# A change to a kernel

A Trainium2 kernel in Tile. Each change is traced through the code before it is run; then its result is given, and at the end why.

## The inputs

From the reference program:

~~~python
D_MODEL = 1024
BATCH = 1
SEQ = 1024
DEPTH = 2
HEAD_DIM = 64
D_MIX = D_MODEL
HA = (D_MIX // 2) // (2 * HEAD_DIM)
HB = (D_MIX // 4) // HEAD_DIM
HC = (D_MIX // 4) // HEAD_DIM
WA = HA * 2 * HEAD_DIM
WB = HB * HEAD_DIM
WC = HC * HEAD_DIM
ROT_DIM = HEAD_DIM // 4
ROPE_THETA = 500000.0
Q_BLOCK = 128
LN_EPS = 1e-5
SUBLN_EPS = 1e-5
DEEPNORM_ALPHA = (2 * DEPTH) ** 0.25
DEEPNORM_BETA = (8 * DEPTH) ** -0.25
SPLIT_SIZES = (WA, WA, WA, WA, WB, WB, WB, HB, WB, WC, WC, WC, WC)
VALUE_SEGMENTS = (2, 6, 11)
D_IN = sum(SPLIT_SIZES)
SPLIT_POINTS = tuple(int(v) for v in np.cumsum(SPLIT_SIZES)[:-1])
kernel_name = 'hybrid_diff_fox_stickbreak_heads'
_drawn_inputs = setup_inputs
def setup_inputs(seed: int = 0) -> dict:
    key = jax.random.key(seed)
    ks = jax.random.split(key, 13)
    x = jax.random.normal(ks[0], (BATCH, SEQ, D_MODEL), jnp.float32)
    ln_in_g = 1.0 + 0.02 * jax.random.normal(ks[1], (D_MODEL,), jnp.float32)
    ln_in_b = 0.02 * jax.random.normal(ks[2], (D_MODEL,), jnp.float32)
    col_scale = jnp.concatenate([
        jnp.full((n,), DEEPNORM_BETA if i in VALUE_SEGMENTS else 1.0, jnp.float32)
        for i, n in enumerate(SPLIT_SIZES)])
    w_in = (jax.random.normal(ks[3], (DEPTH, D_MODEL, D_IN), jnp.float32)
            * (D_MODEL ** -0.5) * col_scale)
    b_forget = 1.0 + 0.1 * jax.random.normal(ks[4], (DEPTH, HB), jnp.float32)
    lambda_q1 = 0.1 * jax.random.normal(ks[5], (DEPTH, HEAD_DIM), jnp.float32)
    lambda_k1 = 0.1 * jax.random.normal(ks[6], (DEPTH, HEAD_DIM), jnp.float32)
    lambda_q2 = 0.1 * jax.random.normal(ks[7], (DEPTH, HEAD_DIM), jnp.float32)
    lambda_k2 = 0.1 * jax.random.normal(ks[8], (DEPTH, HEAD_DIM), jnp.float32)
    subln_g = 1.0 + 0.02 * jax.random.normal(ks[9], (DEPTH, 2 * HEAD_DIM), jnp.float32)
    w_out = (jax.random.normal(ks[10], (DEPTH, D_MIX, D_MODEL), jnp.float32)
             * (D_MIX ** -0.5) * DEEPNORM_BETA)
    ln_g = 1.0 + 0.02 * jax.random.normal(ks[11], (DEPTH, D_MODEL), jnp.float32)
    ln_b = 0.02 * jax.random.normal(ks[12], (DEPTH, D_MODEL), jnp.float32)
    return {'x': x, 'ln_in_g': ln_in_g, 'ln_in_b': ln_in_b, 'w_in': w_in,
            'b_forget': b_forget, 'lambda_q1': lambda_q1, 'lambda_k1': lambda_k1,
            'lambda_q2': lambda_q2, 'lambda_k2': lambda_k2, 'subln_g': subln_g,
            'w_out': w_out, 'ln_g': ln_g, 'ln_b': ln_b}
def setup_inputs(seed=0):
    import zlib
    import numpy as np
    out = dict(_drawn_inputs(seed))
    spreads = {}
    factors = {'b_forget': 64.0,
     'lambda_q1': 5.308,
     'lambda_q2': 3.882,
     'lambda_k2': 5.603,
     'subln_g': 8.0}
    for name, (base, spread) in spreads.items():
        noise = np.random.default_rng([zlib.crc32(name.encode()), seed]).standard_normal(out[name].shape)
        drawn = base * np.exp(spread * noise) if base else spread * noise
        out[name] = __import__('jax').numpy.asarray(drawn.astype(out[name].dtype))
    for name, factor in factors.items():
        out[name] = (out[name] * factor).astype(out[name].dtype)
    return out
~~~

## The kernel

This version passes the check below.

~~~python
import math
from contextlib import ExitStack
import concourse.bass as bass
import concourse.tile as tile
from concourse import mybir
from concourse._compat import with_exitstack
F32 = mybir.dt.float32
F32R = mybir.dt.float32r
AF = mybir.ActivationFunctionType
ALU = mybir.AluOpType
PSUM = bass.MemoryType.PSUM
DRAM = bass.MemoryType.DRAM
P = 128
D = 1024
S = 1024
NB = S // P
NK = D // P
DEPTH = 2
HALF = 512
EPS = 1e-5
ALPHA = (2 * DEPTH) ** 0.25
QSCALE = 0.125
AQ, AK, AV, AG = 0, 512, 1024, 1536
BQ, BK, BV, BF, BG = 2048, 2304, 2560, 2816, 2820
CQ, CK, CV, CG = 3076, 3332, 3588, 3844
def f32(ap):
    return ap.bitcast(F32)
def row_pieces(n):
    cut = {640: 384, 768: 384, 896: 512, 1024: 512}.get(n, n)
    return [(0, cut)] + ([(cut, n)] if cut < n else [])
@with_exitstack
def tile_trunk(ctx, tc, x, ln_in_g, ln_in_b, w_in, b_forget, lambda_q1, lambda_k1, lambda_q2,
               lambda_k2, subln_g, w_out, ln_g, ln_b, c_ident, c_mask, c_tri, c_rope, out):
    nc = tc.nc
    const = ctx.enter_context(tc.tile_pool(name="const", bufs=1))
    sb = ctx.enter_context(tc.tile_pool(name="sb", bufs=1))
    tiny = ctx.enter_context(tc.tile_pool(name="tiny", bufs=3))
    ps = ctx.enter_context(tc.tile_pool(name="ps", bufs=1, space=PSUM))
    dr = ctx.enter_context(tc.tile_pool(name="dr", bufs=1, space=DRAM))
    bufs = {"hT": 4, "K": 4, "Q1": 8, "Q2": 4, "e": 4, "wT": 2, "v": 2, "praw": 2, "y": 2, "gate": 1,
            "ou": 2, "wraw": 3, "whi": 5, "wlo": 5, "xy": 1, "yp": 1, "cs": 1}
    pbufs = {"acc": 2, "S": 4, "T": 2}
    def big(tag, name, shape=(P, S), dt=F32):
        return sb.tile(list(shape), dt, tag=tag, name=name, bufs=bufs[tag])
    def bank(tag, name, shape=(P, HALF)):
        return ps.tile(list(shape), F32, tag=tag, name=name, bufs=pbufs[tag])
    ident = const.tile([P, P], F32, name="ident")
    mask = const.tile([P, D + P], F32, name="mask")
    mhalf = const.tile([P, 4], F32, name="mhalf")
    h_dram = [dr.tile([S, D], F32, name=f"h_dram{l}") for l in range(DEPTH)]
    y_dram = [dr.tile([D, S], F32, name=f"y_dram{l}") for l in range(DEPTH)]
    c_dram = [dr.tile([NB * 4, P], F32, name=f"c_dram{l}") for l in range(DEPTH)]
    def load_gb(g_row, b_row, key):
        gt, bt = big("praw", f"lng_{key}"), big("praw", f"lnb_{key}")
        nc.sync.dma_start(gt, g_row.partition_broadcast(P))
        nc.sync.dma_start(bt, b_row.partition_broadcast(P))
        return gt, bt
    def norm_block(r, gt, bt, key, on_act=False):
        mv = tiny.tile([P, 2], F32, tag="mv", name=f"mv_{key}")
        if on_act:
            junk = big("Q1", f"junk_{key}", (P, HALF))
            sm = tiny.tile([P, 4], F32, tag="sm", name=f"sm_{key}")
            for a in range(2):
                nc.scalar.activation(junk, r[:, a * HALF:(a + 1) * HALF], AF.Copy, accum_out=sm[:, a:a + 1])
            nc.vector.tensor_scalar(mv[:, 0:1], sm[:, 0:1], sm[:, 1:2], 1.0 / D, ALU.add, ALU.mult)
            nc.vector.tensor_scalar(mv[:, 1:2], mv[:, 0:1], -1.0, None, ALU.mult)
            for a in range(2):
                nc.scalar.activation(junk, r[:, a * HALF:(a + 1) * HALF], AF.Square, bias=mv[:, 1:2],
                                     accum_out=sm[:, 2 + a:3 + a])
            nc.vector.tensor_tensor(mv[:, 1:2], sm[:, 2:3], sm[:, 3:4], ALU.add)
            nc.vector.tensor_scalar(mv[:, 1:2], mv[:, 1:2], 1.0 / D, None, ALU.mult)
        else:
            st = tiny.tile([P, 2, 6], F32, tag="st", name=f"st_{key}")
            for a in range(2):
                nc.vector.bn_stats(st[:, a, :], r[:, a * HALF:(a + 1) * HALF])
            nc.vector.bn_aggr(mv, st)
        rs = tiny.tile([P, 1], F32, tag="rs", name=f"rs_{key}")
        nc.gpsimd.tensor_scalar(rs, mv[:, 1:2], EPS, None, ALU.add)
        nc.gpsimd.tensor_tensor(rs, rs, mhalf[:, 0:1], ALU.pow)
        nc.vector.scalar_tensor_tensor(r, r, mv[:, 0:1], gt, ALU.subtract, ALU.mult)
        nc.vector.scalar_tensor_tensor(r, r, rs, bt, ALU.mult, ALU.add)
        return r
    def new_ht(key):
        return [[big("hT", f"hT_{key}_{a}_{b}", (P, NK, HALF), F32R) for b in range(2)] for a in range(2)]
    def spread(h, blk, hts, key):
        half, c = divmod(blk, 4)
        hi, lo = hts[half]
        cols = slice(c * P, (c + 1) * P)
        for n in range(2):
            t = bank("T", f"ht_ps_{key}_{n}")
            for k in range(4):
                m = (4 * n + k) * P
                nc.tensor.transpose(out=t[:, k * P:(k + 1) * P], in_=h[:, m:m + P], identity=ident)
            t3 = t.rearrange("p (k s) -> p k s", k=4)
            hs = hi[:, 4 * n:4 * n + 4, cols]
            nc.scalar.copy(hs, t3)
            nc.vector.tensor_tensor(lo[:, 4 * n:4 * n + 4, cols], t3, f32(hs), ALU.subtract)
    def split_w(raw, shape, key, lo_engine=None):
        hi, lo = big("whi", f"whi_{key}", shape, F32R), big("wlo", f"wlo_{key}", shape, F32R)
        nc.scalar.copy(hi, raw)
        (lo_engine or nc.gpsimd).tensor_tensor(lo, raw, f32(hi), ALU.subtract)
        return hi, lo
    def load_w(layer, col, n, key, lo_engine=None):
        kn = 4 if n == P else 2
        res = []
        for k in range(0, NK, kn):
            raw = big("wraw", f"wr_{key}_{k}", (P, kn, n))
            src = w_in[layer, k * P:(k + kn) * P, col:col + n].rearrange("(k p) c -> p k c", p=P)
            nc.sync.dma_start(raw, src)
            hi, lo = split_w(raw, (P, kn, n), f"{key}_{k}", lo_engine)
            res += [(hi[:, j, :], lo[:, j, :]) for j in range(kn)]
        return res
    def proj_cols(hts, w, evac, key):
        for half in range(2):
            hhi, hlo = hts[half]
            acc = bank("acc", f"acc_{key}_{half}")
            for k in range(NK):
                whi, wlo = w[k]
                nc.tensor.matmul(acc, lhsT=whi, rhs=hhi[:, k, :], start=k == 0, stop=False)
                nc.tensor.matmul(acc, lhsT=whi, rhs=hlo[:, k, :], start=False, stop=False)
                nc.tensor.matmul(acc, lhsT=wlo, rhs=hhi[:, k, :], start=False, stop=k == NK - 1)
            evac(half, acc)
    def proj_rows(hts, ws, n, evac, key):
        for blk in range(NB):
            hhi, hlo = hts[blk // 4]
            c = slice((blk % 4) * P, (blk % 4 + 1) * P)
            acc = bank("acc", f"acr_{key}_{blk}")
            for k in range(NK):
                whi, wlo = ws[k]
                nc.tensor.matmul(acc[:, :n], lhsT=hhi[:, k, c], rhs=whi, start=k == 0, stop=False)
                nc.tensor.matmul(acc[:, :n], lhsT=hhi[:, k, c], rhs=wlo, start=False, stop=False)
                nc.tensor.matmul(acc[:, :n], lhsT=hlo[:, k, c], rhs=whi, start=False, stop=k == NK - 1)
            evac(blk, acc)
    def split_rows(src, dst, cols, scale):
        for s in range(2):
            a, b = slice(64 * s, 64 * s + 64), slice(64 - 64 * s, 128 - 64 * s)
            hi = dst[s][a, cols]
            nc.scalar.activation(hi, src[a], AF.Copy, scale=scale)
            if scale == 1.0:
                nc.vector.tensor_tensor(dst[s][b, cols], src[a], f32(hi), ALU.subtract)
            else:
                nc.vector.scalar_tensor_tensor(dst[s][b, cols], src[a], scale, f32(hi), ALU.mult, ALU.subtract)
    def swapped(q1, key):
        res = [[None, None], [None, None]]
        for half in range(2):
            for s in range(2):
                q2 = big("Q2", f"Q2_{key}_{s}_{half}", (P, HALF), F32R)
                nc.sync.dma_start(f32(q2)[0:64], f32(q1[s][half])[64:128])
                nc.sync.dma_start(f32(q2)[64:128], f32(q1[s][half])[0:64])
                res[s][half] = q2
        return res
    def proj_gate(layer, hts, col, y, key):
        w = load_w(layer, col, P, f"g{key}")
        def evac(half, acc):
            cs = slice(half * HALF, (half + 1) * HALF)
            g = big("gate", f"gate_{key}_{half}", (P, HALF))
            nc.scalar.activation(g, acc, AF.Silu)
            nc.vector.tensor_tensor(y[:, cs], y[:, cs], g, ALU.mult)
        proj_cols(hts, w, evac, f"g{key}")
    def proj_v(layer, hts, col, n, key, fx=None, ws=None):
        v = big("v", f"v_{key}", (P, NB, 256))
        ws = ws or load_w(layer, col, n, f"v{key}")
        def evac(blk, acc):
            nc.vector.tensor_copy(v[:, blk, :], acc[:, :256])
            if fx is not None:
                x_t, bias = fx
                nc.vector.tensor_tensor(x_t[:, blk * 4:blk * 4 + 4], acc[:, 256:260], bias, ALU.add)
        proj_rows(hts, ws, n, evac, f"v{key}")
        return v
    def proj_heads(layer, hts, col, is_q, key, rope=None):
        scale = QSCALE if is_q else 1.0
        res = [[None, None], [None, None]] if is_q else [None, None]
        raw = big("praw", f"praw_{key}") if rope is not None else None
        def dest(half):
            if is_q:
                for s in range(2):
                    res[s][half] = big("Q1", f"Q1_{key}_{s}_{half}", (P, HALF), F32R)
                return [res[s][half] for s in range(2)], slice(0, HALF)
            if half == 0:
                for s in range(2):
                    res[s] = big("K", f"K_{key}_{s}", (P, S), F32R)
            return res, slice(half * HALF, (half + 1) * HALF)
        def evac(half, acc):
            if rope is None:
                d, cs = dest(half)
                split_rows(acc, d, cs, scale)
                return
            hs = slice(half * HALF, (half + 1) * HALF)
            nc.scalar.activation(raw[:, hs], acc, AF.Copy, scale=scale)
            xy, yp = big("xy", f"xy_{key}_{half}", (64, HALF)), big("yp", f"yp_{key}_{half}", (32, HALF))
            for s in range(2):
                r0 = 64 * s
                nc.sync.dma_start(xy[16 * s:16 * s + 16], raw[r0:r0 + 16, hs])
                nc.sync.dma_start(xy[32 + 16 * s:32 + 16 * s + 8], raw[r0 + 8:r0 + 16, hs])
                nc.sync.dma_start(xy[32 + 16 * s + 8:32 + 16 * s + 16], raw[r0:r0 + 8, hs])
            nc.gpsimd.tensor_tensor(xy, xy, rope[:, hs], ALU.mult)
            nc.sync.dma_start(yp, xy[32:64])
            nc.gpsimd.tensor_tensor(xy[0:32], xy[0:32], yp, ALU.add)
            for s in range(2):
                nc.sync.dma_start(raw[64 * s:64 * s + 16, hs], xy[16 * s:16 * s + 16])
            d, cs = dest(half)
            split_rows(raw[:, hs], d, cs, 1.0)
        proj_cols(hts, load_w(layer, col, P, key), evac, key)
        return res
    def scores(i, kst, q1, q2, key):
        half, rows = i // 4, slice((i % 4) * P, (i % 4 + 1) * P)
        res = []
        for a, b in row_pieces((i + 1) * P):
            sc = bank("S", f"S_{key}_{a}")
            nc.tensor.matmul(sc[:, :b - a], lhsT=q1[half][:, rows], rhs=kst[:, a:b], start=True, stop=False)
            nc.tensor.matmul(sc[:, :b - a], lhsT=q2[half][:, rows], rhs=kst[:, a:b], start=False, stop=True)
            res.append((a, b, sc[:, :b - a]))
        return res
    def neg_max(pieces, other, e, key):
        lowest = 3.0e38
        for a, b, sc in pieces:
            nm = tiny.tile([P, 1], F32, tag="nm", name=f"nm_{key}_{a}", bufs=6)
            nc.vector.tensor_tensor_reduce(e[:, a:b], sc, other[:, a:b], -1.0, lowest, ALU.add, ALU.min, nm)
            lowest = nm
        return lowest
    def transposed(w, i, key):
        n = (i + 1) * P
        wt = big("wT", f"wT_{key}")
        for a in range(0, n, HALF):
            m = min(HALF, n - a)
            t = bank("T", f"T_{key}_{a}")
            for c in range(0, m, P):
                nc.tensor.transpose(out=t[:, c:c + P], in_=w[:, a + c:a + c + P], identity=ident)
            if a == 0:
                nc.scalar.copy(wt[:, a:a + m], t[:, :m])
            else:
                nc.vector.tensor_copy(wt[:, a:a + m], t[:, :m])
        return wt
    def attn_a(layer, head, kst, q1, q2, v, vcol, y, nlam, sg):
        key = f"A{layer}{head}"
        z1 = tiny.tile([P, NB], F32, tag="z1", name=f"z1_{key}", bufs=2)
        ss = tiny.tile([P, NB], F32, tag="ss", name=f"ss_{key}", bufs=2)
        ou, tails = None, []
        def tail(i, ou):
            cs = slice(i - 3, i + 1)
            rs = tiny.tile([P, 4], F32, tag="rsa", name=f"rsa_{key}_{i}", bufs=2)
            nc.vector.scalar_tensor_tensor(rs, z1[:, cs], EPS, z1[:, cs], ALU.mult, ALU.mult)
            nc.vector.tensor_tensor(rs, rs, ss[:, cs], ALU.add)
            nc.gpsimd.tensor_tensor(rs, rs, mhalf, ALU.pow)
            t = bank("T", f"To_{key}_{i}")
            for b in range(4):
                nc.vector.tensor_scalar(ou[:, b, :], ou[:, b, :], rs[:, b:b + 1], None, ALU.mult)
                nc.tensor.transpose(out=t[:, b * P:(b + 1) * P], in_=ou[:, b, :], identity=ident)
            nc.vector.tensor_scalar(y[:, (i - 3) * P:(i + 1) * P], t, sg, None, ALU.mult)
        for i in range(NB):
            n = (i + 1) * P
            es = []
            for s in range(2):
                k2 = f"{key}_{i}_{s}"
                sc = scores(i, kst[s], q1[s], q2[s], k2)
                e = big("e", f"e_{k2}")
                nm = neg_max(sc, mask[:, D + P - n:], e, k2)
                if s == 0:
                    z = z1[:, i:i + 1]
                else:
                    z = tiny.tile([P, 1], F32, tag="z2", name=f"z2_{k2}")
                nc.scalar.activation(e[:, :n], e[:, :n], AF.Exp, bias=nm, scale=-1.0, accum_out=z)
                es.append(e)
            c = tiny.tile([P, 1], F32, tag="c", name=f"c_{key}_{i}")
            nc.vector.reciprocal(c, z)
            nc.vector.scalar_tensor_tensor(c, c, nlam, z1[:, i:i + 1], ALU.mult, ALU.mult)
            w = es[0]
            nc.vector.scalar_tensor_tensor(w[:, :n], es[1][:, :n], c, w[:, :n], ALU.mult, ALU.add)
            wt = transposed(w, i, f"{key}_{i}")
            o = bank("T", f"O_{key}_{i}")
            for j in range(i + 1):
                nc.tensor.matmul(o[:, :P], lhsT=wt[:, j * P:(j + 1) * P], rhs=v[:, j, vcol:vcol + P],
                                 start=j == 0, stop=j == i)
            if i % 4 == 0:
                ou = big("ou", f"ou_{key}_{i}", (P, 4, P))
            nc.vector.tensor_copy(ou[:, i % 4, :], o[:, :P])
            nc.scalar.activation(es[1][:, :P], ou[:, i % 4, :], AF.Square, scale=P ** -0.5, accum_out=ss[:, i:i + 1])
            if i % 4 == 3:
                tails.append((i, ou))
            if i == 5:
                tail(*tails.pop())
        return lambda: tail(*tails.pop())
    def attn_pair(layer, kind, pair, kst, q1, q2, v, y, negc=None):
        key = f"{kind}{layer}{pair}"
        for i in (range(NB) if kind == "C" else range(NB - 1, -1, -1)):
            n = (i + 1) * P
            wts = []
            for s in range(2):
                k2 = f"{key}_{i}_{s}"
                sc = scores(i, kst[s], q1[s], q2[s], k2)
                if kind == "B":
                    diag = negc[s][:, n - P:n]
                    nc.gpsimd.tensor_tensor(diag, diag, mask[:, D:], ALU.add)
                    w = big("e", f"e_{k2}")
                    nm = neg_max(sc, negc[s], w, k2)
                    z = tiny.tile([P, 1], F32, tag="z2", name=f"z2_{k2}")
                    nc.scalar.activation(w[:, :n], w[:, :n], AF.Exp, bias=nm, scale=-1.0, accum_out=z)
                    nc.vector.reciprocal(z, z)
                    nc.vector.tensor_scalar(w[:, :n], w[:, :n], z, None, ALU.mult)
                else:
                    f, w = big("e", f"f_{k2}"), big("e", f"s_{k2}")
                    for a, b, p in sc:
                        nc.scalar.activation(f[:, a:b], p, AF.Sigmoid, scale=-1.0)
                        nc.scalar.activation(w[:, a:b], p, AF.Sigmoid)
                    fr = f[:, :n][:, ::-1]
                    nc.vector.tensor_tensor_scan(fr, fr, mask[:, :n], 0.0, ALU.mult, ALU.max)
                    nc.gpsimd.memset(w[:, n - 1:n], 0.0)
                    nc.vector.tensor_tensor(w[:, :n - 1], w[:, :n - 1], f[:, 1:n], ALU.mult)
                wts.append(transposed(w, i, k2))
            o = bank("T", f"O_{key}_{i}")
            for j in range(i + 1):
                for s in range(2):
                    vc = (2 * pair + s) * 64
                    nc.tensor.matmul(o[64 * s:64 * s + 64, :P], lhsT=v[:, j, vc:vc + 64],
                                     rhs=wts[s][:, j * P:(j + 1) * P], start=j == 0, stop=j == i)
            nc.vector.tensor_copy(y[:, i * P:(i + 1) * P], o[:, :P])
    def layer_scalars(layer):
        lam_init = 0.8 - 0.6 * math.exp(-0.3 * layer)
        ex = []
        for n, (a, b) in enumerate(((lambda_q1, lambda_k1), (lambda_q2, lambda_k2))):
            lt = big("ou", f"lt_{layer}{n}", (P, 2, 64))
            nc.sync.dma_start(lt[:, 0, :], a[layer].partition_broadcast(P))
            nc.sync.dma_start(lt[:, 1, :], b[layer].partition_broadcast(P))
            d = tiny.tile([P, 1], F32, tag="ld", name=f"ld_{layer}{n}", bufs=2)
            nc.vector.tensor_tensor_reduce(lt[:, 0, :], lt[:, 0, :], lt[:, 1, :], 1.0, 0.0, ALU.mult, ALU.add, d)
            nc.scalar.activation(d, d, AF.Exp)
            ex.append(d)
        nlam = tiny.tile([P, 1], F32, tag="nlam", name=f"nlam_{layer}", bufs=2)
        nc.vector.scalar_tensor_tensor(nlam, ex[1], -lam_init, ex[0], ALU.add, ALU.subtract)
        sg = tiny.tile([P, 1], F32, tag="sg", name=f"sg_{layer}", bufs=2)
        nc.sync.dma_start(sg, subln_g[layer].unsqueeze(1))
        nc.vector.tensor_scalar(sg, sg, 1.0 - lam_init, None, ALU.mult)
        bias = tiny.tile([P, 4], F32, tag="bf", name=f"bf_{layer}", bufs=2)
        nc.sync.dma_start(bias, b_forget[layer].partition_broadcast(P))
        return nlam, sg, bias
    def forget(layer, xt):
        n = NB * 4
        def t(nm):
            return tiny.tile([P, n], F32, tag=f"fg{nm}", name=f"fg{nm}_{layer}", bufs=1)
        a, u, w, d = t("a"), t("u"), t("w"), t("d")
        tri = big("ou", f"tri_{layer}", (P, 2, P))
        nc.sync.dma_start(tri, c_tri)
        nc.vector.scalar_tensor_tensor(a, xt, -1.0, xt, ALU.mult, ALU.max)
        nc.scalar.activation(u, a, AF.Exp, scale=-1.0)
        nc.vector.tensor_scalar(w, u, 1.0, None, ALU.add)
        nc.vector.scalar_tensor_tensor(d, w, -1.0, u, ALU.add, ALU.subtract)
        nc.vector.reciprocal(a, w)
        nc.vector.tensor_tensor(d, d, a, ALU.mult)
        nc.scalar.activation(w, w, AF.Ln)
        nc.vector.tensor_tensor(w, w, d, ALU.subtract)
        nc.vector.scalar_tensor_tensor(xt, xt, 0.0, w, ALU.min, ALU.subtract)
        c = bank("T", f"cps_{layer}")
        nc.tensor.matmul(c[:, :n], lhsT=tri[:, 0, :], rhs=xt, start=True, stop=False)
        for b in range(1, NB):
            nc.tensor.matmul(c[:, 4 * b:n], lhsT=tri[:, 1, :], rhs=xt[:, :n - 4 * b], start=False, stop=b == NB - 1)
        nc.vector.tensor_scalar(u, c[:, :n], -1.0, None, ALU.mult)
        ct = bank("T", f"ctp_{layer}")
        nc.tensor.transpose(out=ct[:n, :P], in_=u, identity=ident)
        cs = big("ou", f"cs_{layer}", (n, P))
        nc.vector.tensor_copy(cs, ct[:n, :P])
        nc.sync.dma_start(c_dram[layer], cs)
        negc = []
        cv = c_dram[layer].rearrange("(b h) s -> h b s", h=4)
        pair = big("v", f"negc_{layer}", (P, 2, NB, P))
        for hh, m in enumerate((big("cs", f"negc_{layer}0", (P, NB, P)), big("praw", f"negc_{layer}1", (P, NB, P)),
                                pair[:, 0], pair[:, 1])):
            nc.sync.dma_start(m, cv[hh].partition_broadcast(P))
            negc.append(m.rearrange("p b s -> p (b s)"))
        return negc
    OUT_ORDER = (6, 7, 0, 1, 2, 3, 4, 5)
    def load_wout(layer):
        halves = []
        def take(tag):
            name = f"wo_{layer}_{len(halves)}"
            size = {"K": 2, "v": 4, "cs": 2}.get(tag, 1)
            t = big(tag, name, (P, size, HALF), F32R)
            halves.extend(t[:, m, :] for m in range(size))
        for tag, count in (("K", 2), ("Q1", 4), ("xy", 1), ("yp", 1), ("cs", 1), ("Q1", 4), ("Q2", 4), ("K", 2), ("v", 2)):
            for _ in range(count):
                take(tag)
        res = {}
        for n, e in enumerate(OUT_ORDER):
            his, los = halves[4 * n:4 * n + 2], halves[4 * n + 2:4 * n + 4]
            for a in range(2):
                raw = big("wraw", f"wor_{layer}_{e}_{a}", (P, HALF))
                nc.sync.dma_start(raw, w_out[layer, e * P:(e + 1) * P, a * HALF:(a + 1) * HALF])
                nc.scalar.copy(his[a], raw)
                nc.vector.tensor_tensor(los[a], raw, f32(his[a]), ALU.subtract)
            res[e] = list(zip(his, los))
        return res
    def out_block(layer, blk, wo, ylast, key):
        rows = slice(blk * P, (blk + 1) * P)
        yhi, ylo = big("e", f"yhi_{key}", (P, NK, P), F32R), big("e", f"ylo_{key}", (P, NK, P), F32R)
        for e0, en in ((0, 4), (4, 1), (6, 2)):
            raw = big("wraw", f"yr_{key}_{e0}", (P, en, P))
            nc.sync.dma_start(raw, y_dram[layer][e0 * P:(e0 + en) * P, rows].rearrange("(k p) s -> p k s", p=P))
            nc.scalar.copy(yhi[:, e0:e0 + en, :], raw)
            nc.gpsimd.tensor_tensor(ylo[:, e0:e0 + en, :], raw, f32(yhi[:, e0:e0 + en, :]), ALU.subtract)
        r = big("y", f"r_{key}")
        nc.sync.dma_start(r, h_dram[layer][rows, :])
        accs = [bank("S", f"aco_{key}_{a}") for a in range(2)]
        for a in range(2):
            cs = slice(a * HALF, (a + 1) * HALF)
            for n, e in enumerate(OUT_ORDER):
                whi, wlo = wo[e][a]
                if e == 5:
                    yh, yl = ylast[0][:, rows], ylast[1][:, rows]
                else:
                    yh, yl = yhi[:, e, :], ylo[:, e, :]
                nc.tensor.matmul(accs[a], lhsT=yh, rhs=whi, start=n == 0, stop=False)
                nc.tensor.matmul(accs[a], lhsT=yh, rhs=wlo, start=False, stop=False)
                nc.tensor.matmul(accs[a], lhsT=yl, rhs=whi, start=False, stop=n == NK - 1)
            nc.vector.scalar_tensor_tensor(r[:, cs], r[:, cs], ALPHA, accs[a], ALU.mult, ALU.add)
        return r
    nc.vector.memset(mhalf, -0.5)
    gt = bt = wv0 = None
    hts = new_ht("0")
    for blk in range(NB):
        r = big("e" if blk < 4 else "K", f"x_{blk}")
        nc.sync.dma_start(r, x[0, blk * P:(blk + 1) * P, :])
        if blk == 0:
            gt, bt = load_gb(ln_in_g, ln_in_b, "in")
            nc.sync.dma_start(ident, c_ident)
            wv0 = load_w(0, CV, 256, "vC00", nc.vector)
        norm_block(r, gt, bt, f"in{blk}", blk % 2 == 1)
        spread(r, blk, hts, f"in{blk}")
        nc.sync.dma_start(h_dram[0][blk * P:(blk + 1) * P, :], r)
    nc.sync.dma_start(mask, c_mask)
    COLS = {"q": {"C": CQ, "A": AQ, "B": BQ}, "k": {"C": CK, "A": AK, "B": BK}, "g": {"C": CG, "A": AG, "B": BG}}
    EBASE = {"A": 0, "B": 4, "C": 6}
    START = ("vC0", "qC0", "kC0")
    FOLLOW = {"C0": ("qC1", "kC1", "qA0"), "C1": ("kA0", "vA0", "gC0", "qA1"), "A0": ("kA1", "gC1", "vA2", "qA2"),
              "A1": ("kA2", "gA0", "qA3"), "A2": ("kA3", "gA1", "vB0"), "A3": ("qB0", "kB0", "gA2"),
              "B0": ("qB1", "kB1", "gA3"), "B1": ("gB0", "gB1")}
    for layer in range(DEPTH):
        got, vs, ys, extra = {}, {}, {}, {}
        def project(step):
            op, kind, n = step[0], step[1], int(step[2])
            u = step[1:]
            key = f"{op}{kind}{layer}{n}"
            if op in "qk":
                got[step] = proj_heads(layer, hts, COLS[op][kind] + P * n, op == "q", key,
                                       extra["rope"] if kind == "A" else None)
            elif op == "v":
                col, width = {"C": (CV, 256), "A": (AV + P * n, 256), "B": (BV, 260)}[kind]
                fx = None
                if kind == "B":
                    xt = tiny.tile([P, NB * 4], F32, tag="fx", name=f"fx_{layer}", bufs=1)
                    fx = (xt, extra["bias"])
                vs[u] = vs[f"{kind}{n + 1}"] = proj_v(layer, hts, col, width, key, fx, wv0 if layer == 0 and kind == "C" else None)
                if kind == "B":
                    extra["negc"] = forget(layer, xt)
            else:
                y = ys.pop(u)
                proj_gate(layer, hts, COLS["g"][kind] + P * n, y, key)
                if u != "B1":
                    e = EBASE[kind] + n
                    nc.sync.dma_start(y_dram[layer][e * P:(e + 1) * P, :], y)
                    return
                extra["ylast"] = yl = (big("wT", f"ylhi_{layer}", (P, S), F32R), big("wT", f"yllo_{layer}", (P, S), F32R))
                for a in range(2):
                    cs = slice(a * HALF, (a + 1) * HALF)
                    nc.scalar.copy(yl[0][:, cs], y[:, cs])
                    nc.vector.tensor_tensor(yl[1][:, cs], y[:, cs], f32(yl[0][:, cs]), ALU.subtract)
        for step in START:
            project(step)
        extra["rope"] = big("cs", f"rope_{layer}", (64, S))
        nc.sync.dma_start(extra["rope"], c_rope)
        nlam, sg, extra["bias"] = layer_scalars(layer)
        for u, steps in FOLLOW.items():
            kind, m = u[0], int(u[1])
            key = f"{kind}{layer}{m}"
            q1, kst = got.pop("q" + u), got.pop("k" + u)
            q2 = swapped(q1, key)
            y = ys[u] = big("y", f"y_{key}")
            if kind == "A":
                rest = attn_a(layer, m, kst, q1, q2, vs[u], (m % 2) * P, y, nlam, sg)
            else:
                attn_pair(layer, kind, m, kst, q1, q2, vs[u], y, extra["negc"][2 * m:2 * m + 2] if kind == "B" else None)
            for n, step in enumerate(steps):
                project(step)
                if kind == "A" and n == 0:
                    rest()
        ylast = extra["ylast"]
        gt, bt = load_gb(ln_g[layer], ln_b[layer], f"l{layer}")
        wo = load_wout(layer)
        last = layer == DEPTH - 1
        nxt = None if last else new_ht(str(layer + 1))
        for blk in range(NB):
            key = f"o{layer}{blk}"
            r = out_block(layer, blk, wo, ylast, key)
            norm_block(r, gt, bt, key)
            rows = slice(blk * P, (blk + 1) * P)
            if last:
                nc.sync.dma_start(out[0, rows, :], r)
            else:
                spread(r, blk, nxt, key)
                nc.sync.dma_start(h_dram[layer + 1][rows, :], r)
        hts = nxt
_INS = ["x", "ln_in_g", "ln_in_b", "w_in", "b_forget", "lambda_q1", "lambda_k1", "lambda_q2",
        "lambda_k2", "subln_g", "w_out", "ln_g", "ln_b"]
def _constants():
    import numpy as np
    ident = np.eye(P, dtype=np.float32)
    qi, ki = np.arange(P)[:, None], np.arange(P)[None, :]
    inv = np.float32(500000.0) ** (-np.arange(0, 16, 2, dtype=np.float32) / np.float32(16))
    ang = (np.arange(S, dtype=np.float32)[:, None] * inv[None, :].astype(np.float32)).astype(np.float32)
    cos, sin = np.cos(ang).T.astype(np.float32), np.sin(ang).T.astype(np.float32)
    return {
        "c_ident": ident,
        "c_mask": np.concatenate([ident[:, ::-1], np.zeros((P, D - P), np.float32),
                                  np.where(ki <= qi, 0.0, -1e30).astype(np.float32)], axis=1),
        "c_tri": np.stack([(qi <= ki).astype(np.float32), np.ones((P, P), np.float32)], axis=1),
        "c_rope": np.concatenate([np.tile(np.concatenate([cos, cos]), (2, 1)),
                                  np.tile(np.concatenate([-sin, sin]), (2, 1))]),
    }
def kernel(**inputs):
    import numpy as np
    import concourse.bacc as bacc
    from concourse.bass_utils import run_bass_kernel_spmd
    nc = bacc.Bacc("TRN2", target_bir_lowering=False, num_devices=1)
    arrays, args = {}, []
    for name, a in [(n, inputs[n]) for n in _INS] + list(_constants().items()):
        a = np.ascontiguousarray(a)
        arrays[f"in_{name}_dram"] = a
        args.append(nc.dram_tensor(f"in_{name}_dram", a.shape, mybir.dt.from_np(a.dtype), kind="ExternalInput").ap())
    args.append(nc.dram_tensor("out_dram", (1, S, D), F32, kind="ExternalOutput").ap())
    with tile.TileContext(nc) as tc:
        tile_trunk(tc, *args)
    r = run_bass_kernel_spmd(nc, [arrays], core_ids=[0])
    return r.results[0]["out_dram"]
~~~

## The check

Each version is built for the chip and then run in the instruction-level simulator with its race detector on. The run must end, and the outputs must be finite and agree with the reference within bounds. A version can fail by a data race, a semaphore race, a deadlock, NaN or inf, wrong values, a read of memory that it has not written, or a refusal by the build. The simulator fills memory that was never written with NaN and refuses most reads of bytes that still belong to an earlier tile. Tile gives a tile its slot at its first write; tiles of one tag take their slots in the order in which the code first writes them, while other ready work may be reordered; a deadlock over slots is found when the kernel is built. The race detector takes semaphore waits and drains, with what follows from them, as order. Queue order serves between TensorE's matmuls and transposes, except in the row-tile case below; on another engine it does not order a compute instruction's write after an earlier compute instruction's read, whatever the distance. It also counts as data races, when nothing orders them, two engines on one PSUM bank and 32-partition quadrant, reads included; two matmuls from different row tiles of one tiling mode into one bank and quadrant; and two Pool instructions in which different Q7 cores both read or both write the same 16 partitions, the cores being counted from each operand's start partition. A wait on an engine's compute instruction covers its earlier compute instructions. Most reads of SBUF or PSUM bytes last written under another tensor's name are refused, padding included.

## Change 1, to the kernel above

~~~diff
--- before.py
+++ after.py
@@ -28,6 +28,8 @@
 def row_pieces(n):
     cut = {640: 384, 768: 384, 896: 512, 1024: 512}.get(n, n)
     return [(0, cut)] + ([(cut, n)] if cut < n else [])
+SCORE_US = [2 * sum(0.0945 if b - a == P else (b - a) / 2370 for a, b in row_pieces((i + 1) * P)) for i in range(NB)]
+LAG = (0, 1, 2, 4)
 @with_exitstack
 def tile_trunk(ctx, tc, x, ln_in_g, ln_in_b, w_in, b_forget, lambda_q1, lambda_k1, lambda_q2,
                lambda_k2, subln_g, w_out, ln_g, ln_b, c_ident, c_mask, c_tri, c_rope, out):
@@ -119,6 +121,7 @@
                 nc.tensor.matmul(acc, lhsT=whi, rhs=hhi[:, k, :], start=k == 0, stop=False)
                 nc.tensor.matmul(acc, lhsT=whi, rhs=hlo[:, k, :], start=False, stop=False)
                 nc.tensor.matmul(acc, lhsT=wlo, rhs=hhi[:, k, :], start=False, stop=k == NK - 1)
+                yield 0.65
             evac(half, acc)
     def proj_rows(hts, ws, n, evac, key):
         for blk in range(NB):
@@ -130,6 +133,7 @@
                 nc.tensor.matmul(acc[:, :n], lhsT=hhi[:, k, c], rhs=whi, start=k == 0, stop=False)
                 nc.tensor.matmul(acc[:, :n], lhsT=hhi[:, k, c], rhs=wlo, start=False, stop=False)
                 nc.tensor.matmul(acc[:, :n], lhsT=hlo[:, k, c], rhs=whi, start=False, stop=k == NK - 1)
+                yield 0.33
             evac(blk, acc)
     def split_rows(src, dst, cols, scale):
         for s in range(2):
@@ -140,9 +144,9 @@
                 nc.vector.tensor_tensor(dst[s][b, cols], src[a], f32(hi), ALU.subtract)
             else:
                 nc.vector.scalar_tensor_tensor(dst[s][b, cols], src[a], scale, f32(hi), ALU.mult, ALU.subtract)
-    def swapped(q1, key):
+    def swapped(q1, key, halves):
         res = [[None, None], [None, None]]
-        for half in range(2):
+        for half in halves:
             for s in range(2):
                 q2 = big("Q2", f"Q2_{key}_{s}_{half}", (P, HALF), F32R)
                 nc.sync.dma_start(f32(q2)[0:64], f32(q1[s][half])[64:128])
@@ -156,7 +160,7 @@
             g = big("gate", f"gate_{key}_{half}", (P, HALF))
             nc.scalar.activation(g, acc, AF.Silu)
             nc.vector.tensor_tensor(y[:, cs], y[:, cs], g, ALU.mult)
-        proj_cols(hts, w, evac, f"g{key}")
+        yield from proj_cols(hts, w, evac, f"g{key}")
     def proj_v(layer, hts, col, n, key, fx=None, ws=None):
         v = big("v", f"v_{key}", (P, NB, 256))
         ws = ws or load_w(layer, col, n, f"v{key}")
@@ -165,7 +169,7 @@
             if fx is not None:
                 x_t, bias = fx
                 nc.vector.tensor_tensor(x_t[:, blk * 4:blk * 4 + 4], acc[:, 256:260], bias, ALU.add)
-        proj_rows(hts, ws, n, evac, f"v{key}")
+        yield from proj_rows(hts, ws, n, evac, f"v{key}")
         return v
     def proj_heads(layer, hts, col, is_q, key, rope=None):
         scale = QSCALE if is_q else 1.0
@@ -200,7 +204,7 @@
                 nc.sync.dma_start(raw[64 * s:64 * s + 16, hs], xy[16 * s:16 * s + 16])
             d, cs = dest(half)
             split_rows(raw[:, hs], d, cs, 1.0)
-        proj_cols(hts, load_w(layer, col, P, key), evac, key)
+        yield from proj_cols(hts, load_w(layer, col, P, key), evac, key)
         return res
     def scores(i, kst, q1, q2, key):
         half, rows = i // 4, slice((i % 4) * P, (i % 4 + 1) * P)
@@ -234,20 +238,8 @@
     def attn_a(layer, head, kst, q1, q2, v, vcol, y, nlam, sg):
         key = f"A{layer}{head}"
         z1 = tiny.tile([P, NB], F32, tag="z1", name=f"z1_{key}", bufs=2)
-        ss = tiny.tile([P, NB], F32, tag="ss", name=f"ss_{key}", bufs=2)
-        ou, tails = None, []
-        def tail(i, ou):
-            cs = slice(i - 3, i + 1)
-            rs = tiny.tile([P, 4], F32, tag="rsa", name=f"rsa_{key}_{i}", bufs=2)
-            nc.vector.scalar_tensor_tensor(rs, z1[:, cs], EPS, z1[:, cs], ALU.mult, ALU.mult)
-            nc.vector.tensor_tensor(rs, rs, ss[:, cs], ALU.add)
-            nc.gpsimd.tensor_tensor(rs, rs, mhalf, ALU.pow)
-            t = bank("T", f"To_{key}_{i}")
-            for b in range(4):
-                nc.vector.tensor_scalar(ou[:, b, :], ou[:, b, :], rs[:, b:b + 1], None, ALU.mult)
-                nc.tensor.transpose(out=t[:, b * P:(b + 1) * P], in_=ou[:, b, :], identity=ident)
-            nc.vector.tensor_scalar(y[:, (i - 3) * P:(i + 1) * P], t, sg, None, ALU.mult)
-        for i in range(NB):
+        ws, wts, ous = {}, {}, {}
+        def soft(i):
             n = (i + 1) * P
             es = []
             for s in range(2):
@@ -255,36 +247,52 @@
                 sc = scores(i, kst[s], q1[s], q2[s], k2)
                 e = big("e", f"e_{k2}")
                 nm = neg_max(sc, mask[:, D + P - n:], e, k2)
-                if s == 0:
-                    z = z1[:, i:i + 1]
-                else:
-                    z = tiny.tile([P, 1], F32, tag="z2", name=f"z2_{k2}")
+                z = z1[:, i:i + 1] if s == 0 else tiny.tile([P, 1], F32, tag="z2", name=f"z2_{k2}")
                 nc.scalar.activation(e[:, :n], e[:, :n], AF.Exp, bias=nm, scale=-1.0, accum_out=z)
                 es.append(e)
             c = tiny.tile([P, 1], F32, tag="c", name=f"c_{key}_{i}")
             nc.vector.reciprocal(c, z)
             nc.vector.scalar_tensor_tensor(c, c, nlam, z1[:, i:i + 1], ALU.mult, ALU.mult)
-            w = es[0]
-            nc.vector.scalar_tensor_tensor(w[:, :n], es[1][:, :n], c, w[:, :n], ALU.mult, ALU.add)
-            wt = transposed(w, i, f"{key}_{i}")
+            nc.vector.scalar_tensor_tensor(es[0][:, :n], es[1][:, :n], c, es[0][:, :n], ALU.mult, ALU.add)
+            ws[i] = es[0]
+            return 2 * SCORE_US[i]
+        def turn(i):
+            wts[i] = transposed(ws.pop(i), i, f"{key}_{i}")
+            return 0.11 * (i + 1)
+        def mix(i):
+            wt = wts.pop(i)
             o = bank("T", f"O_{key}_{i}")
             for j in range(i + 1):
                 nc.tensor.matmul(o[:, :P], lhsT=wt[:, j * P:(j + 1) * P], rhs=v[:, j, vcol:vcol + P],
                                  start=j == 0, stop=j == i)
             if i % 4 == 0:
-                ou = big("ou", f"ou_{key}_{i}", (P, 4, P))
-            nc.vector.tensor_copy(ou[:, i % 4, :], o[:, :P])
-            nc.scalar.activation(es[1][:, :P], ou[:, i % 4, :], AF.Square, scale=P ** -0.5, accum_out=ss[:, i:i + 1])
-            if i % 4 == 3:
-                tails.append((i, ou))
-            if i == 5:
-                tail(*tails.pop())
-        return lambda: tail(*tails.pop())
+                ous[i // 4] = big("ou", f"ou_{key}_{i}", (P, 4, P))
+            nc.vector.tensor_copy(ous[i // 4][:, i % 4, :], o[:, :P])
+            return 0.22 * (i + 1)
+        def close(i):
+            if i % 4 != 3:
+                return 0.0
+            ou, cs = ous.pop(i // 4), slice(i - 3, i + 1)
+            t = bank("T", f"To_{key}_{i}")
+            ss = tiny.tile([P, 4], F32, tag="ss", name=f"ss_{key}_{i}", bufs=2)
+            rs = tiny.tile([P, 4], F32, tag="rsa", name=f"rsa_{key}_{i}", bufs=2)
+            for b in range(4):
+                nc.scalar.activation(t[:, b * P:(b + 1) * P], ou[:, b, :], AF.Square, scale=P ** -0.5,
+                                     accum_out=ss[:, b:b + 1])
+            nc.vector.scalar_tensor_tensor(rs, z1[:, cs], EPS, z1[:, cs], ALU.mult, ALU.mult)
+            nc.vector.tensor_tensor(rs, rs, ss, ALU.add)
+            nc.gpsimd.tensor_tensor(rs, rs, mhalf, ALU.pow)
+            for b in range(4):
+                nc.vector.tensor_scalar(ou[:, b, :], ou[:, b, :], rs[:, b:b + 1], None, ALU.mult)
+                nc.tensor.transpose(out=t[:, b * P:(b + 1) * P], in_=ou[:, b, :], identity=ident)
+            nc.vector.tensor_scalar(y[:, (i - 3) * P:(i + 1) * P], t, sg, None, ALU.mult)
+            return 0.44
+        return [(i, soft, turn, mix, close) for i in range(NB)]
     def attn_pair(layer, kind, pair, kst, q1, q2, v, y, negc=None):
         key = f"{kind}{layer}{pair}"
-        for i in (range(NB) if kind == "C" else range(NB - 1, -1, -1)):
+        ws, wts = {}, {}
+        def soft(i):
             n = (i + 1) * P
-            wts = []
             for s in range(2):
                 k2 = f"{key}_{i}_{s}"
                 sc = scores(i, kst[s], q1[s], q2[s], k2)
@@ -306,14 +314,23 @@
                     nc.vector.tensor_tensor_scan(fr, fr, mask[:, :n], 0.0, ALU.mult, ALU.max)
                     nc.gpsimd.memset(w[:, n - 1:n], 0.0)
                     nc.vector.tensor_tensor(w[:, :n - 1], w[:, :n - 1], f[:, 1:n], ALU.mult)
-                wts.append(transposed(w, i, k2))
+                ws[i, s] = w
+            return 2 * SCORE_US[i]
+        def turn(i):
+            wts[i] = [transposed(ws.pop((i, s)), i, f"{key}_{i}_{s}") for s in range(2)]
+            return 0.22 * (i + 1)
+        def mix(i):
+            wt = wts.pop(i)
             o = bank("T", f"O_{key}_{i}")
             for j in range(i + 1):
                 for s in range(2):
                     vc = (2 * pair + s) * 64
                     nc.tensor.matmul(o[64 * s:64 * s + 64, :P], lhsT=v[:, j, vc:vc + 64],
-                                     rhs=wts[s][:, j * P:(j + 1) * P], start=j == 0, stop=j == i)
+                                     rhs=wt[s][:, j * P:(j + 1) * P], start=j == 0, stop=j == i)
             nc.vector.tensor_copy(y[:, i * P:(i + 1) * P], o[:, :P])
+            return 0.24 * (i + 1)
+        order = range(NB) if kind == "C" else range(NB - 1, -1, -1)
+        return [(i, soft, turn, mix, None) for i in order]
     def layer_scalars(layer):
         lam_init = 0.8 - 0.6 * math.exp(-0.3 * layer)
         ex = []
@@ -439,20 +456,23 @@
             u = step[1:]
             key = f"{op}{kind}{layer}{n}"
             if op in "qk":
-                got[step] = proj_heads(layer, hts, COLS[op][kind] + P * n, op == "q", key,
-                                       extra["rope"] if kind == "A" else None)
+                got[step] = yield from proj_heads(layer, hts, COLS[op][kind] + P * n, op == "q", key,
+                                                  extra["rope"] if kind == "A" else None)
+                if op == "q":
+                    got["2" + u] = swapped(got[step], key, (1, 0) if kind == "B" else (0, 1))
             elif op == "v":
                 col, width = {"C": (CV, 256), "A": (AV + P * n, 256), "B": (BV, 260)}[kind]
                 fx = None
                 if kind == "B":
                     xt = tiny.tile([P, NB * 4], F32, tag="fx", name=f"fx_{layer}", bufs=1)
                     fx = (xt, extra["bias"])
-                vs[u] = vs[f"{kind}{n + 1}"] = proj_v(layer, hts, col, width, key, fx, wv0 if layer == 0 and kind == "C" else None)
+                vs[u] = vs[f"{kind}{n + 1}"] = yield from proj_v(
+                    layer, hts, col, width, key, fx, wv0 if layer == 0 and kind == "C" else None)
                 if kind == "B":
                     extra["negc"] = forget(layer, xt)
             else:
                 y = ys.pop(u)
-                proj_gate(layer, hts, COLS["g"][kind] + P * n, y, key)
+                yield from proj_gate(layer, hts, COLS["g"][kind] + P * n, y, key)
                 if u != "B1":
                     e = EBASE[kind] + n
                     nc.sync.dma_start(y_dram[layer][e * P:(e + 1) * P, :], y)
@@ -463,24 +483,49 @@
                     nc.scalar.copy(yl[0][:, cs], y[:, cs])
                     nc.vector.tensor_tensor(yl[1][:, cs], y[:, cs], f32(yl[0][:, cs]), ALU.subtract)
         for step in START:
-            project(step)
+            for _ in project(step):
+                pass
         extra["rope"] = big("cs", f"rope_{layer}", (64, S))
         nc.sync.dma_start(extra["rope"], c_rope)
         nlam, sg, extra["bias"] = layer_scalars(layer)
+        pipe, cursor, finished = [], 0, {}
+        def advance():
+            nonlocal cursor
+            cost = 0.0
+            for stage, lag in enumerate(LAG):
+                at = cursor - lag
+                if 0 <= at < len(pipe):
+                    u, blk = pipe[at]
+                    if blk[1 + stage] is not None:
+                        cost += blk[1 + stage](blk[0])
+                    if stage == len(LAG) - 1:
+                        finished[u] = finished.get(u, 0) + 1
+            cursor += 1
+            return cost
         for u, steps in FOLLOW.items():
             kind, m = u[0], int(u[1])
             key = f"{kind}{layer}{m}"
-            q1, kst = got.pop("q" + u), got.pop("k" + u)
-            q2 = swapped(q1, key)
+            q1, kst, q2 = got.pop("q" + u), got.pop("k" + u), got.pop("2" + u)
             y = ys[u] = big("y", f"y_{key}")
             if kind == "A":
-                rest = attn_a(layer, m, kst, q1, q2, vs[u], (m % 2) * P, y, nlam, sg)
+                blocks = attn_a(layer, m, kst, q1, q2, vs[u], (m % 2) * P, y, nlam, sg)
             else:
-                attn_pair(layer, kind, m, kst, q1, q2, vs[u], y, extra["negc"][2 * m:2 * m + 2] if kind == "B" else None)
-            for n, step in enumerate(steps):
-                project(step)
-                if kind == "A" and n == 0:
-                    rest()
+                blocks = attn_pair(layer, kind, m, kst, q1, q2, vs[u], y,
+                                   extra["negc"][2 * m:2 * m + 2] if kind == "B" else None)
+            pipe += [(u, blk) for blk in blocks]
+            fill_all = sum({"v": 21.0}.get(st[0], 10.4) for st in steps)
+            attn_all = 2 * sum(SCORE_US) + (0.33 if kind == "A" else 0.46) * 36
+            filled = attended = 0.0
+            for step in steps:
+                if step[0] == "g":
+                    while finished.get(step[1:], 0) < NB:
+                        attended += advance()
+                for cost in project(step):
+                    filled += cost
+                    while cursor < len(pipe) and attended / attn_all < filled / fill_all:
+                        attended += advance()
+            while cursor < len(pipe):
+                advance()
         ylast = extra["ylast"]
         gt, bt = load_gb(ln_g[layer], ln_b[layer], f"l{layer}")
         wo = load_wout(layer)
~~~

### Trace

1. The diff, hunk by hunk.
 - `SCORE_US` and `LAG = (0, 1, 2, 4)` are host constants.
 - `proj_cols` and `proj_rows` now yield costs, with the same matmuls and the same `acc` banks.
 - `swapped` takes `halves`, which sets the order of the Q2 first writes.
 - `proj_gate`, `proj_v` and `proj_heads` become generators through `yield from`.
 - `attn_a` is cut into soft (tags S, e, nm, z1, z2, c), turn (T, wT), mix (T, ou) and close (T, ss, rsa, y).
 - `attn_pair` is cut into soft (S, e, nm, z2), turn (T, wT) and mix (T, y), with `None` for close.
 - `project` calls `swapped` itself and stores `got["2" + u]`.
 - `advance` runs the four stages at cursor minus lag. The FOLLOW loop interleaves it with the projection generators.
 - The `bufs` and `pbufs` dictionaries are not in the diff: `"wT": 2`, `"e": 4`, `"T": 2`, `"S": 4`.

2. Generators. Does every projection still get drained? START uses `for _ in project(step): pass`, and the later steps use `for cost in project(step)`. The branches that return early still contain a `yield from`, so `project` is a generator on every path. `got[step] = yield from proj_heads(...)` receives `return res`, and `proj_v` returns `v`. `advance` declares `nonlocal cursor`, and `cursor` is bound in the enclosing `tile_trunk` body before any call. The Python side is sound.

3. Names before use. The first unit is C0. `got.pop("qC0")`, `got.pop("kC0")` and `got.pop("2C0")` are all filled by START. For B units, `extra["negc"]` is set by vB0, a step of A2, before B0 is built. `swapped` with `(1, 0)` fills both halves, and B walks its blocks from 7 down, so half 1 is wanted first. No missing operand appears here.

4. First trips of `advance` for C0, layer 0. The pipe holds C0 blocks 0 to 7.
 - cursor 0: soft(0).
 - cursor 1: soft(1), then turn(0).
 - cursor 2: soft(2), then turn(1), then mix(0).
 The order inside one call is fixed by `for stage, lag in enumerate(LAG)`, so turn(1) is written before mix(0).

5. Tag e over these trips. Can soft(1) get its slots? Each C soft makes four e tiles, f and w for s=0 and s=1, against four slots. After soft(0) the two f tiles are dead, while w(0,0) and w(0,1) live until turn(0). In soft(1), f(1,0) and w(1,0) take the two dead slots, and f(1,1) needs w(0,0) released. That release needs the transposes of turn(0), written later in the code but in other tags. They need a T bank, and their copies need wT slots, both free at that moment. Nothing in turn(0) needs an e tile of block 1, and ready work may be moved ahead. This is tight but has no cycle.

6. Tag wT for a C block. `turn` runs `[transposed(...) for s in range(2)]`, and each call makes `wt = big("wT", ...)`. So turn(0) fills both wT slots: wT(0,0) and wT(0,1). They are read by the matmuls of mix(0), `rhs=wt[s][:, j * P:(j + 1) * P]`, and by nothing else. Their slots come back only after those matmuls.

7. Next, turn(1) at cursor 2. For i=1, n is 256, so the loop `range(0, n, HALF)` runs once per s: one T tile per s.
 - T(1,0) takes a bank and is filled by two transposes. Its only reader is `nc.scalar.copy(wt[:, a:a + m], t[:, :m])`, the first write of wT(1,0). That write needs a slot, and both are held by wT(0,0) and wT(0,1) until mix(0).
 - T(1,1) takes the other bank. Its reader is the first write of wT(1,1), which also needs a wT slot.

8. Can mix(0) run ahead and free wT? It begins with `o = bank("T", f"O_{key}_{i}")`, and its first matmul is the first write of that tile. Tiles of one tag are first written in code order, so O(0) comes after T(1,0) and T(1,1) in tag T. By then both banks belong to those two tiles. O(0) needs T(1,0) released; T(1,0) needs its copy; the copy needs wT(0,0) released; wT(0,0) needs the matmuls of mix(0), which need O(0). The ring is closed.

9. Could something else open it? Tag T has two banks by `pbufs`, and neither tile of turn(1) can be released without a wT slot. T(0,0) and T(0,1) finished earlier and hold nothing. Projections use tag acc and scores use tag S, so interleaved projection work neither adds nor frees a T or wT slot. If a projection trip falls between two `advance` calls, the order turn(1) before mix(0) within one call stays. The ring needs no particular timing and appears on every schedule. A middle trip is tighter still: for i=5, turn makes two T tiles per s, four in all, before mix(4).

10. The old order, for comparison of lifetimes. Both `transposed` calls of block i were followed directly by the O(i) matmuls, so the two wT tiles were consumed before any T tile of block i+1 came up. The one-block lag between turn and mix removes this.

11. The A units. One wT per block: turn(i-1) uses one slot while wT(i-2) waits, two in total, so the third is wanted only after mix(i-2). For i up to 3 one T tile per turn gets copied at once. No ring arises inside an A unit, so the fault is that of the pair units.

12. Close of A. ScalarE writes Square results into bank `t`, and the transposes later overwrite the same tile. The dtype is F32, legal for ScalarE in PSUM, and both tile accesses are tracked, so order is added. `ss` is written in all four columns before its read. The ou tiles number two: the ou made by mix(4) coexists with block 3's until close(3), and the next unit's block 0 comes after that. This is not a fault met earlier.

13. Gates. `while finished.get(step[1:], 0) < NB` lets the cursor pass len(pipe), where stages simply skip. For B1 the last unit is flushed this way before its gate reads y. Pair units count `finished` at lag 4 even with a `None` stage. Values would be complete.

14. Weighing. The operands are legal, the new names are all written before use, and no space is added. The slot ring among T(1,0), T(1,1), wT(0,0) and O(0) in C0 of layer 0 is certain and is met while Tile allocates slots, before any simulated value exists. The forecast is a deadlock reported when the kernel is built.

Verdict before the run: it deadlocks (chance of passing: 4 in 100).

### Result

The version deadlocked.

~~~text
DeadlockException: Deadlock detected!
Tile O_C00_0_842 (needed by I-843, InstMatmult from kernel.py::328) is waiting for a slot of tag 'T' of pool 'ps' (bufs=2); all of that tag's slots are held by T_C00_1_0_0_833, T_C00_1_1_0_838.
Tile wT_C00_1_0_832 (needed by I-836, InstTensorCopy from kernel.py::234) is waiting for a slot of tag 'wT' of pool 'sb' (bufs=2); all of that tag's slots are held by wT_C00_0_0_798, wT_C00_0_1_802.
Tile s_C00_3_1_866 (needed by I-868, InstActivation from kernel.py::312) is waiting for a slot of tag 'e' of pool 'sb' (bufs=4); all of that tag's slots are held by f_C00_3_1_865, s_C00_2_0_816, s_C00_2_1_826, s_C00_3_0_856.
Tile S_C00_4_1_384_927 (needed by I-928, InstMatmult from kernel.py::214) is waiting for a slot of tag 'S' of pool 'ps' (bufs=4); all of that tag's slots are held by S_C00_3_1_0_862, S_C00_4_0_0_909, S_C00_4_0_384_912, S_C00_4_1_0_924.
Tile Q2_qC01_0_1_1054 (needed by I-1056, InstDMACopy from kernel.py::153) is waiting for a slot of tag 'Q2' of pool 'sb' (bufs=4); all of that tag's slots are held by Q2_qC00_0_1_642, Q2_qC00_1_1_645, Q2_qC01_0_0_1048, Q2_qC01_1_0_1051.
Tile Q1_qA00_0_1_1361 (needed by I-1363, InstActivation from kernel.py::142) is waiting for a slot of tag 'Q1' of pool 'sb' (bufs=8); all of that tag's slots are held by Q1_qA00_0_0_1316, Q1_qA00_1_0_1317, Q1_qC00_0_1_630, Q1_qC00_1_1_631, Q1_qC01_0_0_899, Q1_qC01_0_1_1042, Q1_qC01_1_0_900, Q1_qC01_1_1_1043.
Tile K_kA00_0_1494 (needed by I-1496, InstActivation from kernel.py::142) is waiting for a slot of tag 'K' of pool 'sb' (bufs=4); all of that tag's slots are held by K_kC00_0_685, K_kC00_1_686, K_kC01_0_1161, K_kC01_1_1162.
Tile gate_gC00_1_2135 (needed by I-2136, InstActivation from kernel.py::161) is waiting for a slot of tag 'gate' of pool 'sb' (bufs=1); all of that tag's slots are held by gate_gC00_0_2107.
[cut]
~~~

## Trying a fix

Step 8 found this ring: O_C00_0_842 waits for T, held by T_C00_1_0_0_833 and T_C00_1_1_0_838; wT_C00_1_0_832 waits for wT_C00_0_0_798 and wT_C00_0_1_802. A repair must write mix(i-1) before turn(i); reordering `advance` keeps every lag.

~~~diff
--- before.py
+++ after.py
@@ -493,6 +493,6 @@
             nonlocal cursor
             cost = 0.0
-            for stage, lag in enumerate(LAG):
-                at = cursor - lag
+            for stage in (0, 2, 1, 3):
+                at = cursor - LAG[stage]
                 if 0 <= at < len(pipe):
                     u, blk = pipe[at]
~~~

Each O tile now precedes the next block's T tiles, and its matmuls free both wT slots. No tile is added. The new risk is a hidden ring elsewhere: `forget` takes two ou slots while A2's second ou lives. By then A2 has had eight `advance` calls, so close(3) is already written and frees one; tri and then cs can share it. Tags e, y and v also appear to wait only on earlier work, which outweighs the remaining doubt. Chance of passing: 85 in 100.

The patched version passed the check.

The pass confirms that writing mix(i-1) before turn(i) opens the ring, and no second deadlock hid behind it; the patched version was not run on a chip. The patch cures the fault, keeps all lags, and gives up writing turn ahead of mix within a trip.

"A repair must" is too strong: four `wT` slots would break this ring, space permitting. "wait only on earlier work" is false: `w(i,1)` waits for turn(i-1), and negc's pair for A3's mixes, all written later.

## Why change 1 failed

The deciding rule comes from the check: tiles of one tag are first written in code order, and a slot is taken at that first write. Ready work may move ahead, but the first write of a tile may not move past that of an earlier tile of its own tag.

Before the change, each block's transposes and its own O matmuls were written before any code of the next block, so no T tile of the next block could stand between a `wT` tile and its reader.

On a chip. The build stops while the instructions are being ordered, so no program exists and nothing reaches a chip.

The trace in hindsight. The forecast was right. Steps 6 to 8 decided it.

Step 5 is false in "f(1,1) needs w(0,0) released". f(1,0) is dead after the multiply into w(1,0), so f(1,1) can take its slot, and the fourth tile w(1,1) is the one that needs a w of block 0. The message shows the same pattern at block 3: `f_C00_3_1_865` is held beside `s_C00_2_0_816`, `s_C00_2_1_826` and `s_C00_3_0_856`, and `s_C00_3_1_866` waits.

The patched version passes with soft still written before turn and four e slots, so tag e, tight as it is, closes no ring of its own.

The last sentence of step 10 is too strong: the patch keeps the one-block lag, and the old order is lost only where turn is also written before mix in the trip. Step 9 holds for C0 but not for every projection: `project` calls `forget` for vB0, and `forget` takes two T tiles.

To carry over. When a loop is cut into lagged stages, write out one trip in code order for each tag with few slots. Where the stage that claims the next tiles is written before the stage that frees the old ones, and the slots do not hold both sets, check that the freeing work needs no tile whose first write must come after those of the waiting tiles, or whose slot they keep from it, across every tag the two stages share.
